# A change to a kernel

A Trainium2 kernel in raw Bass. Each change is traced through the code before it is run; then its result is given, and at the end why.

## The inputs

From the reference program:

~~~python
D_MODEL = 1024
BATCH = 1
SEQ = 256
DEPTH = 2
CHUNK = 64
EPS = 1e-6
NEG_LARGE = -1e30
N_MOD = 6
GLA_HEADS = 4
GLA_DK = 64
GLA_DV = 128
GLA_GATE_RANK = 16
GLA_GATE_NORMALIZER = 16.0
SWA_Q_HEADS = 8
SWA_KV_HEADS = 2
SWA_HEAD_DIM = 64
SWA_WINDOW_CHUNKS = 2
HGRN_HEADS = 4
HGRN_DK = 128
HGRN_DV = 128
N_BRANCHES = 3
BRANCH_WIDTH = 512
D_FF = 2816
N_EXPERTS = 8
TOP_K = 2
D_FF_EXPERT = 3584
MOE_BLOCK = 128
IN_SPLITS = (
    GLA_HEADS * GLA_DK, GLA_HEADS * GLA_DK, GLA_HEADS * GLA_DV, GLA_HEADS * GLA_DV, GLA_GATE_RANK,
    SWA_Q_HEADS * SWA_HEAD_DIM, SWA_KV_HEADS * SWA_HEAD_DIM, SWA_KV_HEADS * SWA_HEAD_DIM,
    HGRN_HEADS * HGRN_DK, HGRN_HEADS * HGRN_DK, HGRN_HEADS * HGRN_DV, HGRN_HEADS * HGRN_DV,
)
D_IN = sum(IN_SPLITS)
kernel_name = 'hybrid_gla_swa_hgrn2_moe_adaln'
_drawn_inputs = setup_inputs
def setup_inputs(seed: int = 0) -> dict:
    key = jax.random.key(seed)
    ks = jax.random.split(key, 24)
    f32 = jnp.float32
    n_dense = (DEPTH + 1) // 2
    n_moe = DEPTH // 2
    def nrm(k, shape, fan_in):
        return jax.random.normal(k, shape, f32) * (fan_in ** -0.5)
    def rnd(k, shape, scale):
        return jax.random.normal(k, shape, f32) * scale
    return {
        'x': jax.random.normal(ks[0], (BATCH, SEQ, D_MODEL), f32),
        'c': jax.random.normal(ks[1], (BATCH, D_MODEL), f32),
        'w_mod': nrm(ks[2], (DEPTH, D_MODEL, N_MOD * D_MODEL), D_MODEL) * 0.5,
        'b_mod': rnd(ks[3], (DEPTH, N_MOD * D_MODEL), 0.02),
        'norm_g': 1.0 + rnd(ks[4], (DEPTH, 4, D_MODEL), 0.05),
        'w_in': nrm(ks[5], (DEPTH, D_MODEL, D_IN), D_MODEL),
        'gla_w_gate': nrm(ks[6], (DEPTH, GLA_GATE_RANK, GLA_HEADS * GLA_DK), GLA_GATE_RANK),
        'gla_b_gate': rnd(ks[7], (DEPTH, GLA_HEADS * GLA_DK), 0.1),
        'gla_norm_g': 1.0 + rnd(ks[8], (DEPTH, GLA_DV), 0.05),
        'swa_sinks': rnd(ks[9], (DEPTH, SWA_Q_HEADS), 1.0),
        'hgrn_lb': rnd(ks[10], (DEPTH, HGRN_HEADS * HGRN_DK), 1.0),
        'hgrn_norm_g': 1.0 + rnd(ks[11], (DEPTH, HGRN_DV), 0.05),
        'w_branch': nrm(ks[12], (DEPTH, N_BRANCHES, BRANCH_WIDTH, D_MODEL), BRANCH_WIDTH),
        'w_merge': nrm(ks[13], (DEPTH, D_MODEL, N_BRANCHES * D_MODEL), D_MODEL),
        'b_merge': rnd(ks[14], (DEPTH, N_BRANCHES * D_MODEL), 0.1),
        'w_out': nrm(ks[15], (DEPTH, D_MODEL, D_MODEL), D_MODEL),
        'ffn_w_gate': nrm(ks[16], (n_dense, D_MODEL, D_FF), D_MODEL),
        'ffn_w_up': nrm(ks[17], (n_dense, D_MODEL, D_FF), D_MODEL),
        'ffn_w_down': nrm(ks[18], (n_dense, D_FF, D_MODEL), D_FF),
        'moe_router': nrm(ks[19], (n_moe, D_MODEL, N_EXPERTS), D_MODEL),
        'moe_w_gate': nrm(ks[20], (n_moe, N_EXPERTS, D_MODEL, D_FF_EXPERT), D_MODEL),
        'moe_w_up': nrm(ks[21], (n_moe, N_EXPERTS, D_MODEL, D_FF_EXPERT), D_MODEL),
        'moe_w_down': nrm(ks[22], (n_moe, N_EXPERTS, D_FF_EXPERT, D_MODEL), D_FF_EXPERT),
    }
def setup_inputs(seed=0):
    import zlib
    import numpy as np
    out = dict(_drawn_inputs(seed))
    spreads = {}
    factors = {}
    for name, (base, spread) in spreads.items():
        noise = np.random.default_rng([zlib.crc32(name.encode()), seed]).standard_normal(out[name].shape)
        drawn = base * np.exp(spread * noise) if base else spread * noise
        out[name] = jnp.asarray(drawn.astype(out[name].dtype))
    for name, factor in factors.items():
        out[name] = (out[name] * factor).astype(out[name].dtype)
    return out
~~~

## The kernel

This version passes the check below. Parts that the changes do not touch are left out, as marked.

~~~python
from contextlib import ExitStack
import concourse.bass as bass
from concourse import mybir
F32 = mybir.dt.float32
F32R = mybir.dt.float32r
BF16 = mybir.dt.bfloat16
I32 = mybir.dt.int32
ALU = mybir.AluOpType
ACT = mybir.ActivationFunctionType
AX = mybir.AxisListType
P = 128
D = 1024
KD = D // P
SEQ = 256
NT = SEQ // P
DEPTH = 2
EPS = 1e-6
D_IN = 4368
D_FF = 2816
D_FFE = 3584
N_EXP = 8
ITEMS = 12
MAX_OVER = 3
FF = 256
N = 512
RING = 3
GQ, GK, GV, GG, GLR, SQ, SK, SV, HQ, HF, HI, HG = 0, 256, 512, 1024, 1536, 1552, 2064, 2192, 2320, 2832, 3344, 3856
W_IN_CHUNKS = [(HF, 512), (HQ, 512), (GQ, 512), (None, 272), (SQ, 512), (GV, 512), (HI, 512), (GG, 512), (HG, 512)]
N_WIN = len(W_IN_CHUNKS)
N_MERGE = 6
MIX_UNITS = 2 * (N_WIN + N_MERGE + 2) + 6
FFN_STEPS = D_FF // FF
MOE_STEPS = D_FFE // FF
U_FFN = MIX_UNITS
U_MIX1 = MIX_UNITS + 3 * FFN_STEPS
U_MOE = U_MIX1 + MIX_UNITS
R_BMOD, R_NORM, R_MERGE, N_ROWS = 0, 24, 40, 52
T_ID, T_ARG = 0, 128
T_F32 = 128 + 9 * 128
B_MASK, B_DIST, B_TRI, B_IOTA, B_ONES, B_ZERO = 0, 1024, 1408, 1536, 1664, 1792
T_BF16 = 1920
N_LEVELS = 7
NEVER = 1e33
class Chain:
    def __init__(self, eng, sem, base=0):
        self.eng, self.sem, self.n, self.base = eng, sem, 0, base
    def link(self, ins):
        self.n += 1
        ins.then_inc(self.sem, 1)
        self.eng.wait_ge(self.sem, self.base + self.n)
class Unit:
    def __init__(self, s, d=0):
        self.s, self.d, self.slot = s, d, s % RING
        self.number = 3 * d + s
        self.landed = 32 * (d + s // RING + 1)
def program(nc, a, out):
    with ExitStack() as ctx:
        def sb(name, shape, dt=F32):
            return ctx.enter_context(nc.sbuf_tensor(name, shape, dt))
        def sem(name):
            return ctx.enter_context(nc.semaphore(name))
        ring = sb("ring", [P, RING, 2048])
# ... lines 63 to 71 left out
        tb = sb("tb", [P, T_BF16], BF16)
        rows = sb("rows", [N_ROWS, N])
        row_cols = sb("row_cols", [P, 4, N_ROWS])
        ones = sb("ones", [P, 1])
        gate_w = sb("gate_w", [17, DEPTH, 256])
        glr_t = sb("glr_t", [17, SEQ])
        head_gain = sb("head_gain", [P, 2 * P])
        sinks = sb("sinks", [P, DEPTH * 8])
        c_rows = sb("c_rows", [KD, P])
        c_col = sb("c_col", [P, KD])
# ... lines 82 to 110 left out
        def tiles(ap, w):
            return ap.rearrange("p (t w) -> p t w", w=w)
# ... lines 113 to 116 left out
        mod_ring = work[:, 0:2048].rearrange("p (s n) -> p s n", n=N)
        mod_acc = work[:, 2048:3072].rearrange("p (s n) -> p s n", n=N)
# ... lines 119 to 129 left out
        ps = ctx.enter_context(nc.psum_tensor("ps", [P, 8, N], F32))
        def banks(i, k=1):
            return ps[:, i:i + k, :].rearrange("p b n -> p (b n)")
        s_const = sem("constants_landed")
        s_rows = sem("rows_landed")
        s_c = sem("c_landed")
        s_par = sem("head_parameters_landed")
# ... lines 137 to 142 left out
        s_unit = [sem(f"unit_landed{i}") for i in range(RING)]
# ... lines 144 to 146 left out
        s_mod = [sem(f"mod_landed{i}") for i in range(4)]
        s_macc = sem("mod_accumulated")
        s_mps = sem("mod_summed")
# ... lines 150 to 214 left out
        s_gat = sem("gathered")
# ... lines 216 to 224 left out
        def w_src(ap, col, width, k0):
            return ap.rearrange("(k p) n -> p k n", p=P)[:, k0:k0 + 4, col:col + width]
        def load(sp, u, parts):
            if u.d is not 0 or u.s >= RING:
                sp.wait_ge(s_lo, u.number - (RING - 1))
            for dst, src in parts:
                sp.dma_start(dst, src).then_inc(s_unit[u.slot], 16)
        def load_plain(sp, u, ap, col, width, k0):
            dst = ring[:, u.slot, :].rearrange("p (k n) -> p k n", n=N)
            src = w_src(ap, col, width, k0)
            load(sp, u, [(dst[:, 0:2, 0:width], src[:, 0:2, :]), (dst[:, 2:4, 0:width], src[:, 2:4, :])])
# ... lines 236 to 246 left out
        def load_down(sp, u, down, e, j):
            dst = ring[:, u.slot, :].rearrange("p (k n) -> p k n", n=D)
            view = down.rearrange("e (r p) n -> e p r n", p=P)
            parts = []
            for k in range(2):
                src = view[bass.ds(e, 1), :, bass.ds(j * 2 + k, 1), :]
                parts.append((dst[:, k, :], src.rearrange("o p k n -> (o p) (k n)")))
            load(sp, u, parts)
# ... lines 255 to 257 left out
        def split_hi(act, u, width=None):
            act.wait_ge(s_unit[u.slot], u.landed)
            if u.d is not 0 or u.s >= RING:
                act.wait_ge(s_used, u.number - (RING - 1))
            nc.scalar.activation(unit_view(w_hi, u, width), unit_view(ring, u, width), ACT.Copy).then_inc(s_hi, 1)
        def split_lo(dve, u, width=None):
            dve.wait_ge(s_hi, u.number + 1)
            nc.vector.tensor_tensor(unit_view(w_lo, u, width), unit_view(ring, u, width),
                                    unit_view(w_hi, u, width).bitcast(F32), ALU.subtract).then_inc(s_lo, 1)
# ... lines 267 to 270 left out
            def __init__(self, eng, split):
                self.eng, self.split, self.n = eng, split, 0
            def upto(self, n, end):
                while self.n < min(n, end):
                    self.split(self.eng, Unit(self.n), narrow(self.n))
                    self.n += 1
        def product(pe, u, left, acc, width, first, last, k0=0, groups=NT):
# ... lines 278 to 290 left out
        G_LAYER = 4 + 11 + 6 + 4 + 4
        def group_bank(g):
            return banks(4 + g % 2)
        def swa_bank(h):
            return ps[:, 4 + h % 2, (h // 2) * 256:(h // 2) * 256 + 256]
        MOD_COLS1 = [0, 1, 2, 3, 6, 7, 8, 9]
        MOD = [(0, c) for c in range(12)] + [(1, c) for c in MOD_COLS1] + [(1, c) for c in (4, 5, 10, 11)]
        def mod_of_win(l, c):
            if l == 0:
                return 4 + c if c < 8 else None
            return 20 + c if c < 4 else None
        ARGS = [("G", p, t) for p in range(2) for t in range(NT)] + [("H", h, t) for h in range(4) for t in range(NT)]
        ROUNDS = [(i, j) for i, (kind, _, _) in enumerate(ARGS) for j in range(2 if kind == "G" else 1)]
        NA, NR = len(ARGS), len(ROUNDS)
        CROSS = [r for r, (i, _) in enumerate(ROUNDS) if ARGS[i][2] == 1]
        NX = len(CROSS)
        def rounds_before(i):
            return sum(1 for q, _ in ROUNDS if q < i)
# ... lines 309 to 325 left out
        BRANCHES = [1, 0, 2]
        block = ctx.enter_context(nc.Block())
        @block.sync
        def _(sp):
            def mix_units(l, base):
                u = base
                for col, width in W_IN_CHUNKS:
                    for k0 in (0, 4):
                        if col is None:
                            load_misc(sp, Unit(u), a["w_in"][l], k0)
                        else:
                            load_plain(sp, Unit(u), a["w_in"][l], col, width, k0)
                        u += 1
                for m in range(N_MERGE):
                    for k0 in (0, 4):
                        load_plain(sp, Unit(u), a["w_merge"][l], m * N, N, k0)
                        u += 1
                for b in BRANCHES:
                    for n in range(2):
                        load_plain(sp, Unit(u), a["w_branch"][l, b], n * N, N, 0)
                        u += 1
                for n in range(2):
                    for k0 in (0, 4):
                        load_plain(sp, Unit(u), a["w_out"][l], n * N, N, k0)
                        u += 1
            def ff_units(base, d0, gate, up, down, e, steps):
                load_up(sp, Unit(base, d0), gate, up, e, 0, 0)
                load_up(sp, Unit(base + 1, d0), gate, up, e, 0, 4)
                with sp.Fori(0, steps - 1) as i:
                    load_up(sp, Unit(base + 2, d0 + i), gate, up, e, i + 1, 0)
                    load_up(sp, Unit(base + 3, d0 + i), gate, up, e, i + 1, 4)
                    load_down(sp, Unit(base + 4, d0 + i), down, e, i)
                load_down(sp, Unit(base + 2, d0 + (steps - 1)), down, e, steps - 1)
            sp.dma_start(c_rows[:], a["c"].rearrange("b (k p) -> (b k) p", p=P)).then_inc(s_c, 16)
            sp.dma_start(tf[:], a["table_f32"]).then_inc(s_const, 16)
            sp.dma_start(rows[0:24, :], a["b_mod"].rearrange("l (c n) -> (l c) n", n=N)).then_inc(s_rows, 16)
            sp.dma_start(rows[24:40, :], a["norm_g"].rearrange("l i (h n) -> (l i h) n", n=N)).then_inc(s_rows, 16)
            sp.dma_start(rows[40:52, :], a["b_merge"].rearrange("l (m n) -> (l m) n", n=N)).then_inc(s_rows, 16)
            sp.dma_start(x.rearrange("p (t d) -> p t d", d=D), a["x"].rearrange("b (t p) d -> (b p) t d", p=P)) \
                .then_inc(s_xin, 16)
            sp.dma_start(tb[:], a["table_bf16"]).then_inc(s_const, 16)
            sp.dma_start(gate_w[0:16, :, :], a["gla_w_gate"].rearrange("l r n -> r l n")).then_inc(s_par, 16)
            sp.dma_start(gate_w[16:17, :, :], a["gla_b_gate"].rearrange("l n -> (l n)").unsqueeze(0)
                         .rearrange("o (l n) -> o l n", n=256)).then_inc(s_par, 16)
            sp.dma_start(glr_t[16:17, :], a["ones_row"]).then_inc(s_par, 16)
            sp.dma_start(sinks[:], a["swa_sinks"].rearrange("l h -> (l h)").unsqueeze(0).to_broadcast([P, 16])) \
                .then_inc(s_par, 16)
            sp.wait_ge(s_macc, 16)
            mix_units(0, 0)
            ff_units(U_FFN, 0, a["ffn_w_gate"], a["ffn_w_up"], a["ffn_w_down"], 0, FFN_STEPS)
            mix_units(1, U_MIX1)
# ... lines 377 to 391 left out
        def _(pool):
            def mod_load(q, l, col, first=False):
                for k in range(KD):
                    s = k % 4
                    if not (first and k < 4):
                        pool.wait_ge(s_macc, 8 * q + (k - 3))
                    pool.dma_start(mod_ring[:, s, :], a["w_mod"][l, k * P:k * P + P, bass.ds(col, N)]) \
                        .then_inc(s_mod[s], 16)
            nc.gpsimd.memset(ones[:], 1.0).then_inc(s_const, 1)
            for q in range(4):
                mod_load(q, 0, q * N, first=(q == 0))
            for l in range(DEPTH):
                if l == 1:
                    pool.wait_ge(s_heads, 2)
# ... lines 406 to 412 left out
                for c in range(N_WIN):
                    q = mod_of_win(l, c)
                    if q is not None:
                        mod_load(q, l, MOD[q][1] * N)
                for i, (kind, n, t) in enumerate(ARGS):
                    pool.wait_ge(s_exp, l * NA + i + 1)
                    if i == 0:
# ... lines 420 to 428 left out
                    nc.gpsimd.tensor_tensor(kv[:, t:t + 7, :], ev[:, t:t + 7, :],
                                            key[:, None, :].to_broadcast([P, 7, P]), ALU.mult).then_inc(s_ke, 1)
                pool.wait_ge(s_heads, 2 * l + 2)
                if l == 1:
# ... lines 433 to 448 left out
        def _(act):
# ... lines 450 to 472 left out
            def ff(base, d0, f0, steps, nt, first=None, early=(), behind=None):
                def silu(j, used):
                    act.wait_ge(s_used, used)
                    act.wait_ge(s_fact, f0 + j)
                    nc.scalar.activation(silu_buf.rearrange("p (t n) -> p t n", n=FF)[:, 0:nt, :], ps[:, 0:nt, 0:FF],
                                         ACT.Silu).then_inc(s_fsilu, 1)
                def act_hi(j):
                    act.wait_ge(s_ftr, f0 + j + 1)
                    w = 2 * nt * P
                    nc.scalar.activation(a_hi[:, 0:w], banks(2)[:, 0:w], ACT.Copy).then_inc(s_fhi, 1)
                def step(j, used):
                    split_hi(act, Unit(base + 2, d0 + j))
                    silu(j, used)
                    split_hi(act, Unit(base + 3, d0 + j))
                    act_hi(j)
                    split_hi(act, Unit(base + 4, d0 + j))
                split_hi(act, Unit(base, d0))
                split_hi(act, Unit(base + 1, d0))
                if first:
                    first()
                for j, extra in enumerate(early or (None,)):
                    step(j, Unit(base + 2, d0).number if j == 0 else Unit(base + 1, d0 + j).number)
                    if extra:
                        extra()
                with act.Fori(len(early) or 1, steps - 1) as j:
                    step(j, Unit(base + 1, d0 + j).number)
                last = steps - 1
                silu(last, Unit(base + 1, d0 + last).number)
                if behind:
                    behind()
                act_hi(last)
                split_hi(act, Unit(base + 2, d0 + last))
            act.wait_ge(s_tr, 1)
            nc.scalar.activation(c_col[:], banks(4)[:, 0:KD], ACT.Silu).then_inc(s_cs, 1)
            for l in range(DEPTH):
                base = l * U_MIX1
# ... lines 509 to 675 left out
            def hg_hi(n):
                act.wait_ge(s_hg, n)
                nc.scalar.activation(x_hi[:, 0:1024], hg_tmp, ACT.Copy).then_inc(s_hghi, 1)
            act.wait_ge(s_ids, 1)
            items = act.value_load(ids[0:1, 0:1], min_val=0, max_val=MAX_OVER) + N_EXP
            hg_hi(1)
            act.wait_ge(s_yzero, 1)
            def result(n):
                act.wait_ge(s_used, Unit(U_MOE, n * MOE_STEPS).number)
                nc.scalar.activation(y_sb, banks(4, 2), ACT.Copy).then_inc(s_ysb, 1)
            with act.Fori(0, items) as it:
                def weights():
                    act.wait_ge(s_selt, it + 1)
                    nc.scalar.activation(sel_t, banks(3)[:, 0:2 * P], ACT.Copy).then_inc(s_selc, 1)
                ff(U_MOE, it * MOE_STEPS, it * MOE_STEPS + FFN_STEPS, MOE_STEPS, 1,
                   first=lambda: result(it), early=(None, None, weights),
                   behind=lambda: hg_hi(it + 2))
            result(items)
            act.wait_ge(s_yadd, items * 2 + 2)
# ... lines 695 to 698 left out
        def _(dve):
            ch = Chain(dve, s_dch)
            sp_ = Splits(dve, split_lo)
            v = nc.vector
            def mod_acc_chunk(q):
                if not (isinstance(q, int) and q == 0):
                    dve.wait_ge(s_mps, q)
                acc = mod_acc[:, 0, :]
                for k in range(KD):
                    s = k % 4
                    dve.wait_ge(s_mod[s], 16 * (2 * q + k // 4 + 1))
                    if k == 0:
                        v.tensor_scalar(acc, mod_ring[:, s, :], c_col[:, 0:1], None, ALU.mult).then_inc(s_macc, 1)
                    else:
                        dve.wait_ge(s_macc, 8 * q + k)
                        v.scalar_tensor_tensor(out=acc, in0=mod_ring[:, s, :], scalar=c_col[:, k:k + 1], in1=acc,
                                               op0=ALU.mult, op1=ALU.add).then_inc(s_macc, 1)
            def mod_take_col(q, index, bank=6):
                dve.wait_ge(s_mps, q + 1)
                v.tensor_copy(index, banks(bank)[:, 0:4].rearrange("p (o j) -> p o j", o=1)).then_inc(s_mev, 1)
            def mod_take(q):
                l, c = MOD[q]
                if c in (4, 5, 10, 11):
                    at = (c // 6) * D + (c % 2) * N
                    dve.wait_ge(s_mps, q + 1)
                    ch.link(v.tensor_copy(g_rows[:, at:at + N], banks(7)))
                    v.tensor_tensor(g_rows[:, at:at + N], banks(6), g_rows[:, at:at + N], ALU.mult).then_inc(s_mev, 1)
                else:
                    mod_take_col(q, mod_col[:, l * 12 + c:l * 12 + c + 1, :])
# ... lines 728 to 784 left out
            def ff(base, d0, f0, steps, nt, mod_steps=0, first=None, early=(), behind=None):
                def mult(j):
                    dve.wait_ge(s_fsilu, f0 + j + 1)
                    s3 = silu_buf.rearrange("p (t n) -> p t n", n=FF)[:, 0:nt, :]
                    a3 = act_buf.rearrange("p (t n) -> p t n", n=FF)[:, 0:nt, :]
                    v.tensor_tensor(a3, s3, ps[:, 0:nt, FF:2 * FF], ALU.mult).then_inc(s_fact, 1)
                def act_lo(j):
                    dve.wait_ge(s_fhi, f0 + j + 1)
                    w = 2 * nt * P
                    v.tensor_tensor(a_lo[:, 0:w], banks(2)[:, 0:w], a_hi[:, 0:w].bitcast(F32), ALU.subtract) \
                        .then_inc(s_flo, 1)
                def step(j):
                    split_lo(dve, Unit(base + 2, d0 + j))
                    mult(j)
                    split_lo(dve, Unit(base + 3, d0 + j))
                    act_lo(j)
                    split_lo(dve, Unit(base + 4, d0 + j))
                split_lo(dve, Unit(base, d0))
                split_lo(dve, Unit(base + 1, d0))
                if first:
                    first()
                if mod_steps:
                    with dve.Fori(0, mod_steps) as j:
                        mod_acc_chunk(j + 12)
                        step(j)
                        mod_take_col(j + 12, mod_col[:, bass.ds(j + (j // 4) * 2 + 12, 1), :], 3)
                    with dve.Fori(mod_steps, steps - 1) as j:
                        step(j)
                else:
                    for j, extra in enumerate(early):
                        step(j)
                        extra()
                    with dve.Fori(len(early), steps - 1) as j:
                        step(j)
                last = steps - 1
                mult(last)
                if behind:
                    behind()
                act_lo(last)
                split_lo(dve, Unit(base + 2, d0 + last))
            dve.wait_ge(s_tr, 2)
            v.tensor_copy(row_cols[:].rearrange("p j r -> p (j r)"), banks(5)[:, 0:4 * N_ROWS]).then_inc(s_free, 1)
            dve.wait_ge(s_cs, 1)
            dve.wait_ge(s_free, 1)
            for q in range(4):
                mod_acc_chunk(q)
                mod_take(q)
            for l in range(DEPTH):
                base = l * U_MIX1
                end = base + MIX_UNITS
# ... lines 835 to 864 left out
                for c in range(N_WIN + 1):
# ... lines 866 to 900 left out
                        ch.link(v.scalar_tensor_tensor(out=log_a, in0=group_bank(gw + 10), scalar=0.0,
                                                       in1=stage_q[:, 0:512], op0=ALU.min, op1=ALU.subtract))
                        v.tensor_scalar(log_a, log_a, 1.0 / 16.0, None, ALU.mult).then_inc(s_free, 1)
                    q = mod_of_win(l, c - 1)
                    if c > 0 and q is not None:
                        mod_take(q)
                    sp_.upto(base + 2 * c + 4, end)
                    q = mod_of_win(l, c) if c < N_WIN else None
                    if q is not None:
                        mod_acc_chunk(q)
                dve.wait_ge(s_par, 16 * 4)
                dve.wait_ge(s_gain, 32 * (l + 1))
                def swa_max(i):
                    g, t = i // 2, i % 2
                    w = P * (t + 1)
                    dve.wait_ge(s_ss, 4 * l + i + 1)
                    dist = tb[:, B_DIST + P * t:B_DIST + P * t + w]
                    for h in range(4):
                        slope = 2.0 ** -(4 * g + h + 1)
                        ins = v.scalar_tensor_tensor(out=e_buf[:, h * 256:h * 256 + w], in0=dist, scalar=-slope,
                                                     in1=swa_bank(h)[:, 0:w], op0=ALU.mult, op1=ALU.add)
                    ins.then_inc(s_sst, 1)
                    dve.wait_ge(s_sst, 4 * l + i + 1)
                    sink = sinks[:, l * 8 + 4 * g:l * 8 + 4 * g + 4]
                    ch.link(v.tensor_reduce(soft[:, 0, :], e_buf.rearrange("p (h w) -> p h w", w=256)[:, :, 0:w],
                                            AX.X, ALU.max))
                    ch.link(v.tensor_tensor(soft[:, 0, :], soft[:, 0, :], sink, ALU.max))
                    ch.link(v.tensor_scalar(soft[:, 1, :], soft[:, 0, :], -1.0, None, ALU.mult))
                    v.tensor_tensor(soft[:, 2, :], sink, soft[:, 0, :], ALU.subtract).then_inc(s_nm, 1)
# ... lines 930 to 1103 left out
            def current(i):
                mch.link(v.tensor_copy(cur[:, 0:2].rearrange("p (o t) -> p o t", o=1), pos_items[:, bass.ds(i, 1), :]))
                mch.link(v.tensor_copy(cur[:, 2:4].rearrange("p (o t) -> p o t", o=1), w_items[:, bass.ds(i, 1), :]))
            def select():
                for t in range(NT):
                    ins = v.tensor_scalar(sel[:, t * P:t * P + P], iota, cur[:, t:t + 1], None, ALU.is_equal)
                ins.then_inc(s_sel, 1)
            def gathered(n):
                dve.wait_ge(s_gat, n)
                for k in range(KD):
                    ins = v.tensor_scalar(hg_tmp[:, k * P:k * P + P], banks(6, 2)[:, k * P:k * P + P],
                                          s_col[:, k:k + 1], b_col[:, k:k + 1], ALU.mult, ALU.add)
                ins.then_inc(s_hg, 1)
            def gathered_low(n):
                dve.wait_ge(s_hghi, n)
                v.tensor_tensor(x_lo[:, 0:1024], hg_tmp, x_hi[:, 0:1024].bitcast(F32), ALU.subtract) \
                    .then_inc(s_hglo, 1)
            def add_rows(n, t, bank):
                dve.wait_ge(s_scat, 2 * n + t + 1)
                y = y_acc[:, t * D:t * D + D]
                v.tensor_tensor(y, y, banks(bank, 2), ALU.add).then_inc(s_yadd, 1)
# ... lines 1125 to 1130 left out
            with dve.Fori(0, items) as it:
                mch.base = it * 2
                def first():
                    for t in range(NT):
                        ins = v.tensor_scalar(sel_w[:, t * P:t * P + P], iota, cur[:, t:t + 1], cur[:, 2 + t:3 + t],
                                              ALU.is_equal, ALU.mult)
                    ins.then_inc(s_selw, 1)
                    dve.wait_ge(s_selw, it + 1)
                    current(it + 1)
                    select()
                ff(U_MOE, it * MOE_STEPS, it * MOE_STEPS + FFN_STEPS, MOE_STEPS, 1, first=first,
                   early=(lambda: add_rows(it, 0, 6), lambda: add_rows(it, 1, 6), lambda: gathered(it + 2)),
                   behind=lambda: gathered_low(it + 2))
            add_rows(items, 0, 6)
            add_rows(items, 1, 4)
# ... lines 1146 to 1148 left out
        def _(pe):
            t_ = nc.tensor
            def row(r):
                return ident[0:N_ROWS, r:r + 1].to_broadcast([N_ROWS, P])
            def mod_sum_col(q, bank=6):
                pe.wait_ge(s_macc, 8 * q + 8)
                if not (isinstance(q, int) and q == 0):
                    pe.wait_ge(s_mev, q)
                for j in range(4):
                    mm = t_.matmul(banks(bank)[:, j:j + 1], mod_acc[:, 0, j * P:j * P + P], ones[:], start=True, stop=True)
                mm.then_inc(s_mps, 1)
            def mod_sum(q):
                l, c = MOD[q]
                if c not in (4, 5, 10, 11):
                    mod_sum_col(q)
                    return
                pe.wait_ge(s_mev, q)
                gain = R_NORM + (l * 4 + (1 if c < 6 else 3)) * 2 + c % 2
                t_.matmul(banks(7), row(gain), rows[:], start=True, stop=True)
                t_.matmul(banks(6), row(R_BMOD + 12 * l + c), rows[:], start=True, stop=False)
                pe.wait_ge(s_macc, 8 * q + 8)
                t_.matmul(banks(6), ones[:].to_broadcast([P, P]), mod_acc[:, 0, :], start=False, stop=True) \
                    .then_inc(s_mps, 1)
            def turn_group(g, blocks):
                if g >= 3:
                    pe.wait_ge(s_free, g - 2)
                for i, src in enumerate(blocks):
                    mm = t_.transpose(group_bank(g)[:, i * P:i * P + P], src, ident)
                mm.then_inc(s_tr, 1)
# ... lines 1178 to 1182 left out
            def stage_groups(g, stage, width=N):
                for i in range(width // 256):
                    turn_group(g + i, [stage[:, t * N + k * P:t * N + k * P + P] for k in (2 * i, 2 * i + 1)
                                       for t in range(NT)])
            def ff(base, d0, f0, steps, nt, left, mod_steps=0, first=None, early=()):
                def up(j, u0, u1):
                    pe.wait_ge(s_fact, f0 + j)
                    acc = [ps[:, t, :] for t in range(nt)]
                    product(pe, u0, left, acc, N, True, False, 0, nt)
                    product(pe, u1, left, acc, N, False, True, 4, nt)
                def turn(j):
                    pe.wait_ge(s_fact, f0 + j + 1)
                    pe.wait_ge(s_flo, f0 + j)
                    for k in range(2):
                        for t in range(nt):
                            at = (k * nt + t) * P
                            mm = t_.transpose(banks(2)[:, at:at + P], act_buf[:, t * FF + k * P:t * FF + k * P + P], ident)
                    mm.then_inc(s_ftr, 1)
                def down(j, u):
                    pe.wait_ge(s_flo, f0 + j + 1)
                    pe.wait_ge(s_lo, u.number + 1)
                    wh = w_hi[:, u.slot, :].rearrange("p (k n) -> p k n", n=D)
                    wl = w_lo[:, u.slot, :].rearrange("p (k n) -> p k n", n=D)
                    for k in range(2):
                        for t in range(nt):
                            at = (k * nt + t) * P
                            hi, lo = a_hi[:, at:at + P], a_lo[:, at:at + P]
                            for n in range(2):
                                for lhs, rhs in ((hi, wh), (hi, wl), (lo, wh)):
                                    mm = t_.matmul(ps[:, 4 + 2 * t + n, :], lhs, rhs[:, k, n * N:n * N + N],
                                                   start=False, stop=False, skip_group_check=True)
                    mm.then_inc(s_used, 1)
                up(0, Unit(base, d0), Unit(base + 1, d0))
                if first:
                    first()
                for b in range(4, 4 + 2 * nt):
                    t_.matmul(ps[:, b, :], tb[:, B_ZERO:B_ZERO + P], tb[:, B_MASK:B_MASK + N], start=True, stop=False,
                              skip_group_check=True)
                turn(0)
                def step(j, extra=None):
                    up(j + 1, Unit(base + 2, d0 + j), Unit(base + 3, d0 + j))
                    down(j, Unit(base + 4, d0 + j))
                    if extra:
                        extra()
                    turn(j + 1)
                if mod_steps:
                    with pe.Fori(0, mod_steps) as j:
                        mod_sum_col(j + 12, 3)
                        step(j)
                    with pe.Fori(mod_steps, steps - 1) as j:
                        step(j)
                else:
                    for j, extra in enumerate(early):
                        step(j, extra)
                    with pe.Fori(len(early), steps - 1) as j:
                        step(j)
                down(steps - 1, Unit(base + 2, d0 + (steps - 1)))
            pe.wait_ge(s_const, 33)
            pe.wait_ge(s_c, 16)
            t_.transpose(banks(4)[:, 0:KD], c_rows[:], ident[0:KD, 0:KD]).then_inc(s_tr, 1)
            pe.wait_ge(s_rows, 48)
            for j in range(4):
                mm = t_.transpose(banks(5)[:, j * N_ROWS:j * N_ROWS + N_ROWS], rows[:, j * P:j * P + P],
                                  ident[0:N_ROWS, 0:N_ROWS])
            mm.then_inc(s_tr, 1)
            for q in range(4):
                mod_sum(q)
            for l in range(DEPTH):
                base = l * U_MIX1
# ... lines 1252 to 1257 left out
                for c in range(N_WIN):
# ... lines 1259 to 1281 left out
                    if c == 5:
                        pe.wait_ge(s_eva, 30 * l + 10)
                        stage_groups(gw + 8, stage_f)
                        if l == 0:
                            pe.wait_ge(s_par, 16 * 4)
                        pe.wait_ge(s_free, gw + 10 - 2)
                        for t in range(NT):
                            mm = t_.matmul(group_bank(gw + 10)[:, t * 256:t * 256 + 256], glr_t[:, t * P:t * P + P],
                                           gate_w[:, l, :], start=True, stop=True)
                        mm.then_inc(s_tr, 1)
                    q = mod_of_win(l, c)
                    if q is not None:
                        mod_sum(q)
                def merge(k):
                    m = k // 2
                    if k % 2 == 0:
                        pe.wait_ge(s_eva, 30 * l + 2 * (N_WIN + m))
                        for t in range(NT):
                            t_.matmul(ps[:, t, :], row(R_MERGE + 6 * l + m), rows[:], start=True, stop=False,
                                      skip_group_check=True)
                    product(pe, Unit(base + 2 * N_WIN + k), model_left, [ps[:, t, :] for t in range(NT)], N,
                            False, k % 2 == 1, 4 * (k % 2))
# ... lines 1304 to 1458 left out
            t_.matmul(banks(7)[:, 8:16], tri, m1, start=False, stop=True)
            t_.matmul(banks(7)[:, 16:24], one, m0, start=True, stop=False)
            t_.matmul(banks(7)[:, 16:24], one, m1, start=False, stop=True).then_inc(s_pos, 1)
            def gather(n):
                pe.wait_ge(s_sel, n)
                for k in range(KD):
                    for t in range(NT):
                        mm = t_.matmul(banks(6, 2)[:, k * P:k * P + P], xhat[:, t * D + k * P:t * D + k * P + P],
                                       sel[:, t * P:t * P + P], start=t == 0, stop=t == NT - 1)
                mm.then_inc(s_gat, 1)
            def item_left(k, t):
                return x_hi[:, k * P:k * P + P], x_lo[:, k * P:k * P + P]
            pe.wait_ge(s_ids, 1)
            items = pe.value_load(ids[0:1, 0:1], min_val=0, max_val=MAX_OVER) + N_EXP
            gather(1)
            for h in range(2):
                mm = t_.matmul(ps[:, 4 + h, :], tb[:, B_ZERO:B_ZERO + P], tb[:, B_MASK:B_MASK + N], start=True, stop=True)
            mm.then_inc(s_yzero, 1)
            def scatter(n, t, bank):
                for h in range(2):
                    mm = t_.matmul(ps[:, bank + h, :], sel_t[:, t * P:t * P + P], y_sb[:, h * N:h * N + N],
                                   start=True, stop=True)
                mm.then_inc(s_scat, 1)
            with pe.Fori(0, items) as it:
                def first():
                    pe.wait_ge(s_ysb, it + 1)
                    pe.wait_ge(s_selc, it + 1)
                    scatter(it, 0, 6)
                def second():
                    pe.wait_ge(s_yadd, 2 * it + 1)
                    scatter(it, 1, 6)
                def third():
                    pe.wait_ge(s_selw, it + 1)
                    for t in range(NT):
                        mm = t_.transpose(banks(3)[:, t * P:t * P + P], sel_w[:, t * P:t * P + P], ident)
                    mm.then_inc(s_selt, 1)
                    pe.wait_ge(s_yadd, 2 * it + 2)
                    gather(it + 2)
                pe.wait_ge(s_hglo, it + 1)
                ff(U_MOE, it * MOE_STEPS, it * MOE_STEPS + FFN_STEPS, MOE_STEPS, 1, item_left, first=first,
                   early=(second, third, None))
            pe.wait_ge(s_ysb, items + 1)
            pe.wait_ge(s_selc, items + 1)
            scatter(items, 0, 6)
            scatter(items, 1, 4)
_INS = ['x', 'c', 'w_mod', 'b_mod', 'norm_g', 'w_in', 'gla_w_gate', 'gla_b_gate', 'gla_norm_g', 'swa_sinks', 'hgrn_lb',
# ... lines 1505 to 1511 left out
        half = P >> (v + 1)
# ... lines 1513 to 1527 left out
def kernel(**inputs):
# ... lines 1529 to 1536 left out
    for name, arr in given.items():
        arrays[f"in_{name}_dram"] = arr
        args[name] = nc.dram_tensor(f"in_{name}_dram", arr.shape, _mybir.dt.from_np(arr.dtype),
                                    kind="ExternalInput").ap()
    out = nc.dram_tensor("out_0_dram", (1, SEQ, D), _mybir.dt.float32, kind="ExternalOutput").ap()
# ... lines 1542 to 1545 left out
~~~

## The check

Each version is built for the chip and then run in the instruction-level simulator with its race detector on. The run must end, and the outputs must be finite and agree with the reference within bounds. A version can fail by a data race, a semaphore race, a deadlock, NaN or inf, wrong values, a read of memory that it has not written, or a refusal by the build. The simulator fills memory that was never written with NaN and refuses most reads of bytes that still belong to an earlier tile. The race detector takes semaphore waits and drains, with what follows from them, as order. Queue order serves between TensorE's matmuls and transposes, except in the row-tile case below; on another engine it does not order a compute instruction's write after an earlier compute instruction's read, whatever the distance. It also counts as data races, when nothing orders them, two engines on one PSUM bank and 32-partition quadrant, reads included; two matmuls from different row tiles of one tiling mode into one bank and quadrant; and two Pool instructions in which different Q7 cores both read or both write the same 16 partitions, the cores being counted from each operand's start partition. A wait on an engine's compute instruction covers its earlier compute instructions. Most reads of SBUF or PSUM bytes last written under another tensor's name are refused, padding included.

## Change 1, to the kernel above

~~~diff
--- before.py
+++ after.py
@@ -40,6 +40,8 @@
 B_MASK, B_DIST, B_TRI, B_IOTA, B_ONES, B_ZERO = 0, 1024, 1408, 1536, 1664, 1792
 T_BF16 = 1920
 N_LEVELS = 7
+FIRST_MOD = 4
+MOD_UNITS = 2 * FIRST_MOD
 NEVER = 1e33
 class Chain:
     def __init__(self, eng, sem, base=0):
@@ -50,9 +52,9 @@
         self.eng.wait_ge(self.sem, self.base + self.n)
 class Unit:
     def __init__(self, s, d=0):
-        self.s, self.d, self.slot = s, d, s % RING
+        self.s, self.d, self.slot = s, d, (s + MOD_UNITS) % RING
         self.number = 3 * d + s
-        self.landed = 32 * (d + s // RING + 1)
+        self.landed = 32 * (d + (s + MOD_UNITS) // RING + 1)
 def program(nc, a, out):
     with ExitStack() as ctx:
         def sb(name, shape, dt=F32):
@@ -73,6 +75,7 @@
         rows = sb("rows", [N_ROWS, N])
         row_cols = sb("row_cols", [P, 4, N_ROWS])
         ones = sb("ones", [P, 1])
+        warm = sb("warm", [P, 1])
         gate_w = sb("gate_w", [17, DEPTH, 256])
         glr_t = sb("glr_t", [17, SEQ])
         head_gain = sb("head_gain", [P, 2 * P])
@@ -227,6 +230,8 @@
         def load(sp, u, parts):
             if u.d is not 0 or u.s >= RING:
                 sp.wait_ge(s_lo, u.number - (RING - 1))
+            elif u.s + MOD_UNITS >= RING:
+                sp.wait_ge(s_macc, 4 * (u.s + MOD_UNITS - (RING - 1)))
             for dst, src in parts:
                 sp.dma_start(dst, src).then_inc(s_unit[u.slot], 16)
         def load_plain(sp, u, ap, col, width, k0):
@@ -356,21 +361,26 @@
                     load_up(sp, Unit(base + 3, d0 + i), gate, up, e, i + 1, 4)
                     load_down(sp, Unit(base + 4, d0 + i), down, e, i)
                 load_down(sp, Unit(base + 2, d0 + (steps - 1)), down, e, steps - 1)
+            def mod_unit(m):
+                load_plain(sp, Unit(m - MOD_UNITS), a["w_mod"][0], MOD[m // 2][1] * N, N, 4 * (m % 2))
             sp.dma_start(c_rows[:], a["c"].rearrange("b (k p) -> (b k) p", p=P)).then_inc(s_c, 16)
             sp.dma_start(tf[:], a["table_f32"]).then_inc(s_const, 16)
             sp.dma_start(rows[0:24, :], a["b_mod"].rearrange("l (c n) -> (l c) n", n=N)).then_inc(s_rows, 16)
             sp.dma_start(rows[24:40, :], a["norm_g"].rearrange("l i (h n) -> (l i h) n", n=N)).then_inc(s_rows, 16)
             sp.dma_start(rows[40:52, :], a["b_merge"].rearrange("l (m n) -> (l m) n", n=N)).then_inc(s_rows, 16)
+            for u in range(RING):
+                mod_unit(u)
             sp.dma_start(x.rearrange("p (t d) -> p t d", d=D), a["x"].rearrange("b (t p) d -> (b p) t d", p=P)) \
                 .then_inc(s_xin, 16)
-            sp.dma_start(tb[:], a["table_bf16"]).then_inc(s_const, 16)
+            sp.dma_start(tb[:], a["table_bf16"]).then_inc(s_par, 16)
             sp.dma_start(gate_w[0:16, :, :], a["gla_w_gate"].rearrange("l r n -> r l n")).then_inc(s_par, 16)
             sp.dma_start(gate_w[16:17, :, :], a["gla_b_gate"].rearrange("l n -> (l n)").unsqueeze(0)
                          .rearrange("o (l n) -> o l n", n=256)).then_inc(s_par, 16)
             sp.dma_start(glr_t[16:17, :], a["ones_row"]).then_inc(s_par, 16)
             sp.dma_start(sinks[:], a["swa_sinks"].rearrange("l h -> (l h)").unsqueeze(0).to_broadcast([P, 16])) \
                 .then_inc(s_par, 16)
-            sp.wait_ge(s_macc, 16)
+            for u in range(RING, MOD_UNITS):
+                mod_unit(u)
             mix_units(0, 0)
             ff_units(U_FFN, 0, a["ffn_w_gate"], a["ffn_w_up"], a["ffn_w_down"], 0, FFN_STEPS)
             mix_units(1, U_MIX1)
@@ -398,8 +408,6 @@
                     pool.dma_start(mod_ring[:, s, :], a["w_mod"][l, k * P:k * P + P, bass.ds(col, N)]) \
                         .then_inc(s_mod[s], 16)
             nc.gpsimd.memset(ones[:], 1.0).then_inc(s_const, 1)
-            for q in range(4):
-                mod_load(q, 0, q * N, first=(q == 0))
             for l in range(DEPTH):
                 if l == 1:
                     pool.wait_ge(s_heads, 2)
@@ -413,7 +421,7 @@
                 for c in range(N_WIN):
                     q = mod_of_win(l, c)
                     if q is not None:
-                        mod_load(q, l, MOD[q][1] * N)
+                        mod_load(q, l, MOD[q][1] * N, first=q == FIRST_MOD)
                 for i, (kind, n, t) in enumerate(ARGS):
                     pool.wait_ge(s_exp, l * NA + i + 1)
                     if i == 0:
@@ -497,11 +505,11 @@
                 with act.Fori(len(early) or 1, steps - 1) as j:
                     step(j, Unit(base + 1, d0 + j).number)
                 last = steps - 1
+                split_hi(act, Unit(base + 2, d0 + last))
                 silu(last, Unit(base + 1, d0 + last).number)
                 if behind:
                     behind()
                 act_hi(last)
-                split_hi(act, Unit(base + 2, d0 + last))
             act.wait_ge(s_tr, 1)
             nc.scalar.activation(c_col[:], banks(4)[:, 0:KD], ACT.Silu).then_inc(s_cs, 1)
             for l in range(DEPTH):
@@ -680,6 +688,7 @@
             items = act.value_load(ids[0:1, 0:1], min_val=0, max_val=MAX_OVER) + N_EXP
             hg_hi(1)
             act.wait_ge(s_yzero, 1)
+            nc.scalar.activation(warm[:], ones[:], ACT.Silu)
             def result(n):
                 act.wait_ge(s_used, Unit(U_MOE, n * MOE_STEPS).number)
                 nc.scalar.activation(y_sb, banks(4, 2), ACT.Copy).then_inc(s_ysb, 1)
@@ -688,7 +697,7 @@
                     act.wait_ge(s_selt, it + 1)
                     nc.scalar.activation(sel_t, banks(3)[:, 0:2 * P], ACT.Copy).then_inc(s_selc, 1)
                 ff(U_MOE, it * MOE_STEPS, it * MOE_STEPS + FFN_STEPS, MOE_STEPS, 1,
-                   first=lambda: result(it), early=(None, None, weights),
+                   first=lambda: result(it), early=(None, None, None, weights, None),
                    behind=lambda: hg_hi(it + 2))
             result(items)
             act.wait_ge(s_yadd, items * 2 + 2)
@@ -700,18 +709,26 @@
             ch = Chain(dve, s_dch)
             sp_ = Splits(dve, split_lo)
             v = nc.vector
-            def mod_acc_chunk(q):
-                if not (isinstance(q, int) and q == 0):
-                    dve.wait_ge(s_mps, q)
-                acc = mod_acc[:, 0, :]
-                for k in range(KD):
+            def mod_acc_half(q, half, slot=None):
+                static = isinstance(q, int)
+                if half == 0 and not (static and q < 2):
+                    dve.wait_ge(s_mps, q if not static or q == 20 else q - 1)
+                acc = mod_acc[:, q % 2 if slot is None else slot, :]
+                for k in range(4 * half, 4 * half + 4):
                     s = k % 4
-                    dve.wait_ge(s_mod[s], 16 * (2 * q + k // 4 + 1))
+                    if static and q < FIRST_MOD:
+                        u = Unit(2 * q + half - MOD_UNITS)
+                        if s == 0:
+                            dve.wait_ge(s_unit[u.slot], u.landed)
+                        src = ring[:, u.slot, s * N:s * N + N]
+                    else:
+                        dve.wait_ge(s_mod[s], 16 * (2 * q - 2 * FIRST_MOD + half + 1))
+                        src = mod_ring[:, s, :]
                     if k == 0:
-                        v.tensor_scalar(acc, mod_ring[:, s, :], c_col[:, 0:1], None, ALU.mult).then_inc(s_macc, 1)
+                        v.tensor_scalar(acc, src, c_col[:, 0:1], None, ALU.mult).then_inc(s_macc, 1)
                     else:
                         dve.wait_ge(s_macc, 8 * q + k)
-                        v.scalar_tensor_tensor(out=acc, in0=mod_ring[:, s, :], scalar=c_col[:, k:k + 1], in1=acc,
+                        v.scalar_tensor_tensor(out=acc, in0=src, scalar=c_col[:, k:k + 1], in1=acc,
                                                op0=ALU.mult, op1=ALU.add).then_inc(s_macc, 1)
             def mod_take_col(q, index, bank=6):
                 dve.wait_ge(s_mps, q + 1)
@@ -805,7 +822,8 @@
                     first()
                 if mod_steps:
                     with dve.Fori(0, mod_steps) as j:
-                        mod_acc_chunk(j + 12)
+                        mod_acc_half(j + 12, 0, 0)
+                        mod_acc_half(j + 12, 1, 0)
                         step(j)
                         mod_take_col(j + 12, mod_col[:, bass.ds(j + (j // 4) * 2 + 12, 1), :], 3)
                     with dve.Fori(mod_steps, steps - 1) as j:
@@ -813,22 +831,26 @@
                 else:
                     for j, extra in enumerate(early):
                         step(j)
-                        extra()
+                        if extra:
+                            extra()
                     with dve.Fori(len(early), steps - 1) as j:
                         step(j)
                 last = steps - 1
+                split_lo(dve, Unit(base + 2, d0 + last))
                 mult(last)
+                act_lo(last)
                 if behind:
                     behind()
-                act_lo(last)
-                split_lo(dve, Unit(base + 2, d0 + last))
             dve.wait_ge(s_tr, 2)
             v.tensor_copy(row_cols[:].rearrange("p j r -> p (j r)"), banks(5)[:, 0:4 * N_ROWS]).then_inc(s_free, 1)
             dve.wait_ge(s_cs, 1)
             dve.wait_ge(s_free, 1)
-            for q in range(4):
-                mod_acc_chunk(q)
-                mod_take(q)
+            for q in range(FIRST_MOD):
+                mod_acc_half(q, 0)
+                mod_acc_half(q, 1)
+                if q > 0:
+                    mod_take(q - 1)
+            mod_take(FIRST_MOD - 1)
             for l in range(DEPTH):
                 base = l * U_MIX1
                 end = base + MIX_UNITS
@@ -901,14 +923,15 @@
                         ch.link(v.scalar_tensor_tensor(out=log_a, in0=group_bank(gw + 10), scalar=0.0,
                                                        in1=stage_q[:, 0:512], op0=ALU.min, op1=ALU.subtract))
                         v.tensor_scalar(log_a, log_a, 1.0 / 16.0, None, ALU.mult).then_inc(s_free, 1)
-                    q = mod_of_win(l, c - 1)
-                    if c > 0 and q is not None:
+                    q = mod_of_win(l, c - 2) if c > 1 else None
+                    if q is not None:
                         mod_take(q)
-                    sp_.upto(base + 2 * c + 4, end)
                     q = mod_of_win(l, c) if c < N_WIN else None
-                    if q is not None:
-                        mod_acc_chunk(q)
-                dve.wait_ge(s_par, 16 * 4)
+                    for half in range(2):
+                        sp_.upto(base + 2 * c + 3 + half, end)
+                        if q is not None:
+                            mod_acc_half(q, half)
+                dve.wait_ge(s_par, 16 * 5)
                 dve.wait_ge(s_gain, 32 * (l + 1))
                 def swa_max(i):
                     g, t = i // 2, i % 2
@@ -1139,7 +1162,8 @@
                     current(it + 1)
                     select()
                 ff(U_MOE, it * MOE_STEPS, it * MOE_STEPS + FFN_STEPS, MOE_STEPS, 1, first=first,
-                   early=(lambda: add_rows(it, 0, 6), lambda: add_rows(it, 1, 6), lambda: gathered(it + 2)),
+                   early=(lambda: add_rows(it, 0, 6), None, lambda: add_rows(it, 1, 6), None,
+                          lambda: gathered(it + 2)),
                    behind=lambda: gathered_low(it + 2))
             add_rows(items, 0, 6)
             add_rows(items, 1, 4)
@@ -1150,24 +1174,24 @@
             t_ = nc.tensor
             def row(r):
                 return ident[0:N_ROWS, r:r + 1].to_broadcast([N_ROWS, P])
-            def mod_sum_col(q, bank=6):
+            def mod_sum_col(q, bank=6, slot=0):
                 pe.wait_ge(s_macc, 8 * q + 8)
                 if not (isinstance(q, int) and q == 0):
                     pe.wait_ge(s_mev, q)
                 for j in range(4):
-                    mm = t_.matmul(banks(bank)[:, j:j + 1], mod_acc[:, 0, j * P:j * P + P], ones[:], start=True, stop=True)
+                    mm = t_.matmul(banks(bank)[:, j:j + 1], mod_acc[:, slot, j * P:j * P + P], ones[:], start=True, stop=True)
                 mm.then_inc(s_mps, 1)
             def mod_sum(q):
                 l, c = MOD[q]
                 if c not in (4, 5, 10, 11):
-                    mod_sum_col(q)
+                    mod_sum_col(q, slot=q % 2)
                     return
                 pe.wait_ge(s_mev, q)
                 gain = R_NORM + (l * 4 + (1 if c < 6 else 3)) * 2 + c % 2
                 t_.matmul(banks(7), row(gain), rows[:], start=True, stop=True)
                 t_.matmul(banks(6), row(R_BMOD + 12 * l + c), rows[:], start=True, stop=False)
                 pe.wait_ge(s_macc, 8 * q + 8)
-                t_.matmul(banks(6), ones[:].to_broadcast([P, P]), mod_acc[:, 0, :], start=False, stop=True) \
+                t_.matmul(banks(6), ones[:].to_broadcast([P, P]), mod_acc[:, q % 2, :], start=False, stop=True) \
                     .then_inc(s_mps, 1)
             def turn_group(g, blocks):
                 if g >= 3:
@@ -1237,7 +1261,7 @@
                     with pe.Fori(len(early), steps - 1) as j:
                         step(j)
                 down(steps - 1, Unit(base + 2, d0 + (steps - 1)))
-            pe.wait_ge(s_const, 33)
+            pe.wait_ge(s_const, 17)
             pe.wait_ge(s_c, 16)
             t_.transpose(banks(4)[:, 0:KD], c_rows[:], ident[0:KD, 0:KD]).then_inc(s_tr, 1)
             pe.wait_ge(s_rows, 48)
@@ -1245,7 +1269,7 @@
                 mm = t_.transpose(banks(5)[:, j * N_ROWS:j * N_ROWS + N_ROWS], rows[:, j * P:j * P + P],
                                   ident[0:N_ROWS, 0:N_ROWS])
             mm.then_inc(s_tr, 1)
-            for q in range(4):
+            for q in range(FIRST_MOD):
                 mod_sum(q)
             for l in range(DEPTH):
                 base = l * U_MIX1
@@ -1283,13 +1307,13 @@
                         pe.wait_ge(s_eva, 30 * l + 10)
                         stage_groups(gw + 8, stage_f)
                         if l == 0:
-                            pe.wait_ge(s_par, 16 * 4)
+                            pe.wait_ge(s_par, 16 * 5)
                         pe.wait_ge(s_free, gw + 10 - 2)
                         for t in range(NT):
                             mm = t_.matmul(group_bank(gw + 10)[:, t * 256:t * 256 + 256], glr_t[:, t * P:t * P + P],
                                            gate_w[:, l, :], start=True, stop=True)
                         mm.then_inc(s_tr, 1)
-                    q = mod_of_win(l, c)
+                    q = mod_of_win(l, c - 1) if c > 0 else None
                     if q is not None:
                         mod_sum(q)
                 def merge(k):
@@ -1459,18 +1483,20 @@
             t_.matmul(banks(7)[:, 8:16], tri, m1, start=False, stop=True)
             t_.matmul(banks(7)[:, 16:24], one, m0, start=True, stop=False)
             t_.matmul(banks(7)[:, 16:24], one, m1, start=False, stop=True).then_inc(s_pos, 1)
-            def gather(n):
+            def gather(n, half):
                 pe.wait_ge(s_sel, n)
-                for k in range(KD):
+                for k in range(4 * half, 4 * half + 4):
                     for t in range(NT):
                         mm = t_.matmul(banks(6, 2)[:, k * P:k * P + P], xhat[:, t * D + k * P:t * D + k * P + P],
                                        sel[:, t * P:t * P + P], start=t == 0, stop=t == NT - 1)
-                mm.then_inc(s_gat, 1)
+                if half:
+                    mm.then_inc(s_gat, 1)
             def item_left(k, t):
                 return x_hi[:, k * P:k * P + P], x_lo[:, k * P:k * P + P]
             pe.wait_ge(s_ids, 1)
             items = pe.value_load(ids[0:1, 0:1], min_val=0, max_val=MAX_OVER) + N_EXP
-            gather(1)
+            gather(1, 0)
+            gather(1, 1)
             for h in range(2):
                 mm = t_.matmul(ps[:, 4 + h, :], tb[:, B_ZERO:B_ZERO + P], tb[:, B_MASK:B_MASK + N], start=True, stop=True)
             mm.then_inc(s_yzero, 1)
@@ -1493,10 +1519,10 @@
                         mm = t_.transpose(banks(3)[:, t * P:t * P + P], sel_w[:, t * P:t * P + P], ident)
                     mm.then_inc(s_selt, 1)
                     pe.wait_ge(s_yadd, 2 * it + 2)
-                    gather(it + 2)
+                    gather(it + 2, 0)
                 pe.wait_ge(s_hglo, it + 1)
                 ff(U_MOE, it * MOE_STEPS, it * MOE_STEPS + FFN_STEPS, MOE_STEPS, 1, item_left, first=first,
-                   early=(second, third, None))
+                   early=(None, second, third, lambda: gather(it + 2, 1), None))
             pe.wait_ge(s_ysb, items + 1)
             pe.wait_ge(s_selc, items + 1)
             scatter(items, 0, 6)
~~~

### Trace

**Step 1. Hunks in order.**
- `FIRST_MOD` = 4 and `MOD_UNITS` = 8 are new.
- `Unit.slot` and `landed` are shifted by 8.
- `warm` [128,1] is new.
- `load` gains a wait on `s_macc`.
- SP loads eight mod units into `ring`, moves `tb` to `s_par`, and drops `wait_ge(s_macc, 16)`.
- Pool drops the loads for q = 0..3, and q = 4 becomes `first`.
- ACT `ff` does its last `split_hi` earlier. ACT gains a warm Silu, and `weights` moves to early step 3.
- DVE gets `mod_acc_half`, a reordered `ff` tail, later takes, split halves, and `s_par` 80.
- PE gets `mod_acc` slot `q % 2`, `s_const` 17, sums one window later, and a halved `gather` (banks 6 and 7).

**Step 2. Ring slots and counts.** For m = 0, s = -8, so the slot is 0 and `landed` is 32*(0+0+1) = 32. For m = 7, the slot is 1 and `landed` is 96 (m = 1, 4, 7). For s = 0, m = 8, the slot is 2 and `landed` is 96 (m = 2, 5, 8). For s = 1 the slot is 0 and `landed` is 128. `load_plain` raises 32 per unit, and each count matches. In loops `s` is static and d adds 32 per trip, as one slot revisit should. Bodies of `load_misc`, `load_up` and `product` are left out.

**Step 3. Can a load overwrite an unread mod unit?** The wait is `4 * (u.s + MOD_UNITS - (RING - 1))`. For m = 3 it is 4, and unit 0 is consumed by q = 0, k = 0..3. For m = 8 it is 24, and unit 5 ends at 24. For m = 10 it is 32, and unit 7 ends at 32. For s = 3 the old branch waits `s_lo` ≥ 1, which is the split of s = 0 in slot 2. Only DVE raises `s_macc`. Each slot is covered, and removing the wait for 16 exposes nothing in `ring`.

**Step 4. Does the start deadlock?** SP issues c, tf, rows and three mod units without a wait. PE needs `s_const` 17 (tf 16 plus memset 1, now the full printed total) and `s_c` 16. ACT makes `c_col` after `s_tr` 1. DVE needs `s_tr` 2, which needs `s_rows` 48, issued first. DVE then raises `s_macc` to 4 and SP goes on. Data check: unit 2q+half holds rows (4*half+s)*128 at column `MOD[q][1]*N`, and DVE reads `s * N:s * N + N` with `c_col[:, k]`. The wait at s == 0 covers both halves. The index is right.

**Step 5. `tb` landing.** It was under `s_const` 33 and is now one of five DMAs on `s_par`, with waits for 80. Printed readers: `dist` on DVE follows its wait for 80, and the PE uses of `B_ZERO` come after window 5's wait. `row` uses `ident`, loaded by tf. An earlier reader in omitted lines cannot be excluded, but none is printed.

**Step 6. Pool loads and `s_mod`.** For q = 4, k = 0..3 issue at once into `work[:, 0:2048]`. The removed q = 0 loads used the same bytes at the same early time. k = 4 waits for 32+1 = 33, the read of slot 0. DVE waits for 16*(8-8+0+1) = 16, then 32; q = 5 waits for 48 and 64. Dynamic q = 12 waits for 16*17, after eight q's of two loads per slot (256). The counts agree.

**Step 7. `mod_acc` slots.** q = 2 waits `s_mps` ≥ 1, so sum 0 has read slot 0. q = 3 waits for 2. q = 11 waits for 10, so sum 9 has read slot 1. Dynamic q = 12 waits for 12; q = 19 waits for 19. q = 20 waits for 20, because sum 19 read slot 0. q = 21 waits for 20 on slot 1, last read by sum 11. q = 22 waits for 21. Slot 1 is `work[:, 2560:3072]`, inside the declared `mod_acc` but not used by the mod path before; other views over `work` are left out.

**Step 8. Do takes and sums cross?** At the start DVE runs acc0, acc1, take0, acc2, take1, acc3, take2, take3. Sum 1 needs `s_mev` 1, and acc3 needs `s_mps` 2; both are reachable. In layer 0, PE window c (1..8) sums q = 3+c. That needs the accumulation from DVE pass c-1 and take 2+c from DVE pass c. Take 2+c needs the sum from PE window c-1. Middle, c = 4: PE sum 7 needs acc 7 (pass 3) and take 6 (pass 4), which needs sum 6 (window 3). Last: sum 11 at window 8 needs take 10 at pass 8; take 11 at pass 9 needs `s_mps` 12. In layer 1, sums 20..23 fall in windows 1..4 and takes in passes 2..5. No cycle appears in the printed lines.

**Step 9. Banks 6 and 7 held longer.** Take 11 now reads bank 6 in pass 9. Would a PE write to bank 6 after window 8 be ordered behind it? Work behind `swa_max` follows it in DVE order. The first args matmuls are left out, so their bank and wait cannot be read; this stays open.

**Step 10. Split halves.** Pass c splits unit 2c+2, accumulates half 0, splits unit 2c+3, then accumulates half 1. Unit 2c+3 needs `s_used` 2c+1, the product of unit 2c in window c, whose splits finished in pass c-1. Half 0 waits only on Pool loads, an older sum and DVE's own earlier accumulations. c = 0, c = 4 and c = 9 (units 20, 21) reach the same totals as before.

**Step 11. `ff` tail.** With L = steps-1, the last unit's number is 3(d0+L)+base+2. `split_hi` waits `s_used` ≥ 3(d0+L)+base, met by the first product of up(L). Silu then waits for one more. PE's up(L) needs the splits and the `mult` made in step L-1. DVE does `split_lo`, `mult`, `act_lo`, then `gathered_low`. `act_lo` needs `act_hi`, behind `hg_hi`, which needs `s_hg` from early step 4. `x_lo` is written after `mult`, whose silu saw up(L) complete. No cycle or overwrite follows.

**Step 12. MoE early steps.** PE first writes scatter 0 to banks 6 and 7, and DVE adds it after step 0. PE step 1 waits `s_yadd` 2it+1 and scatters 1; DVE adds after step 2. Could DVE step 2 need PE past its wait in `third`? Its last split needs `s_used` base+8 for it = 0, given by down(1) in PE step 1, and `act_lo(2)` needs turn(2), also in step 1. So 2it+2 arrives. PE then fills bank 6, and bank 7 in step 3, raising `s_gat` once; DVE waits after step 4. ACT reads bank 3 after step 3, with `s_selt` given in PE step 2. `sel` and `sel_w` are rewritten only after DVE saw `s_gat`. For the last item 14 steps leave the same order. Each gather column group is closed by t = 1 before the next start clears the bank's bits.

**Step 13. `warm`.** `ones` was written by the Pool memset; PE waited `s_const` 17 and ACT waited `s_tr` after it. Silu from SBUF to SBUF is legal, and nobody reads the result. It holds 4 bytes per partition; the SBUF total cannot be formed.

**Step 14. Weighing.** No printed line leads to a failure. The riskiest new access is the later double-buffered mod path. Reuse is closed by `dve.wait_ge(s_mps, q if not static or q == 20 else q - 1)`. What remains is hidden sharing of slot 1 or bank 6, which would be a data race. The forecast is a pass.

Verdict before the run: it passes the check (chance of passing: 79 in 100).

### Result

The version passed the check.

## Why change 1 passed

A near version deadlocked:

~~~text
DeadlockException: Deadlock detected!
simulate(): machine quiescent with 7 timeline(s) still parked — deadlock:
  Core 0: PE waits for SP, SP waits for DVE, DVE waits for PE.
  The program has branches, so an instruction said to be still to come may never run.
  Core 0: PE is stuck at I-4155 (EventSemaphore, just before kernel.py:1263): constants_landed (Sem100) is 17 and must be >= 33. SP I-79 (DMACopy, kernel.py:374) would add 16, but comes 14 instructions after I-61, where SP is stuck.
[cut]
~~~

From that version to this one (the hunks that bear on the fault; 2 others are left out):

~~~diff
--- before.py
+++ after.py
@@ -362,15 +362,16 @@
                     load_down(sp, Unit(base + 4, d0 + i), down, e, i)
                 load_down(sp, Unit(base + 2, d0 + (steps - 1)), down, e, steps - 1)
+            def mod_unit(m):
+                load_plain(sp, Unit(m - MOD_UNITS), a["w_mod"][0], MOD[m // 2][1] * N, N, 4 * (m % 2))
             sp.dma_start(c_rows[:], a["c"].rearrange("b (k p) -> (b k) p", p=P)).then_inc(s_c, 16)
             sp.dma_start(tf[:], a["table_f32"]).then_inc(s_const, 16)
-            for u in range(-MOD_UNITS, 0):
-                q, half = divmod(u + MOD_UNITS, 2)
-                load_plain(sp, Unit(u), a["w_mod"][0], MOD[q][1] * N, N, 4 * half)
             sp.dma_start(rows[0:24, :], a["b_mod"].rearrange("l (c n) -> (l c) n", n=N)).then_inc(s_rows, 16)
             sp.dma_start(rows[24:40, :], a["norm_g"].rearrange("l i (h n) -> (l i h) n", n=N)).then_inc(s_rows, 16)
             sp.dma_start(rows[40:52, :], a["b_merge"].rearrange("l (m n) -> (l m) n", n=N)).then_inc(s_rows, 16)
+            for u in range(RING):
+                mod_unit(u)
             sp.dma_start(x.rearrange("p (t d) -> p t d", d=D), a["x"].rearrange("b (t p) d -> (b p) t d", p=P)) \
                 .then_inc(s_xin, 16)
-            sp.dma_start(tb[:], a["table_bf16"]).then_inc(s_const, 16)
+            sp.dma_start(tb[:], a["table_bf16"]).then_inc(s_par, 16)
             sp.dma_start(gate_w[0:16, :, :], a["gla_w_gate"].rearrange("l r n -> r l n")).then_inc(s_par, 16)
             sp.dma_start(gate_w[16:17, :, :], a["gla_b_gate"].rearrange("l n -> (l n)").unsqueeze(0)
@@ -379,4 +380,6 @@
             sp.dma_start(sinks[:], a["swa_sinks"].rearrange("l h -> (l h)").unsqueeze(0).to_broadcast([P, 16])) \
                 .then_inc(s_par, 16)
+            for u in range(RING, MOD_UNITS):
+                mod_unit(u)
             mix_units(0, 0)
             ff_units(U_FFN, 0, a["ffn_w_gate"], a["ffn_w_up"], a["ffn_w_down"], 0, FFN_STEPS)
@@ -1259,5 +1262,5 @@
                         step(j)
                 down(steps - 1, Unit(base + 2, d0 + (steps - 1)))
-            pe.wait_ge(s_const, 33)
+            pe.wait_ge(s_const, 17)
             pe.wait_ge(s_c, 16)
             t_.transpose(banks(4)[:, 0:KD], c_rows[:], ident[0:KD, 0:KD]).then_inc(s_tr, 1)
~~~

The fragile place is SP's start. `load` now makes mod units wait on DVE: `sp.wait_ge(s_macc, 4 * (u.s + MOD_UNITS - (RING - 1)))` first applies to m = 3, for value 4. DVE reaches its first `s_macc` increment only after `s_tr` 2 and `s_cs` 1. PE's first two `s_tr` increments (one transpose of `c_rows`, then four of `rows`) need `c_rows`, `tf`, the memset and `s_rows` 48.

The passing version issues c, tf, all three `rows` DMAs and only `for u in range(RING): mod_unit(u)` before any wait. Units 3 to 7 come after every other start-up DMA.

The near version ran all eight mod units straight after `tf`. SP parked inside them on DVE, DVE on PE, and PE at `wait_ge(s_const, 33)` with 17. The missing 16 was `tb`, I-79, behind I-61 where SP was stuck. That is the message's cycle.

Lowering the wait to 17 alone would not have freed it (not run): `rows` was also behind the loop, so PE would stop at `s_rows` 48. With the new order, `tb` is issued before m = 3, so a wait for 33 could also be met (not run). Moving `tb` to `s_par` with 80 stops PE waiting for it so early. The rule comes from the code and the message: SP's stream is in order, and a parked wait holds back every later DMA.

The trace in hindsight. The forecast was right. Step 4 decided it: "SP issues c, tf, rows and three mod units without a wait", then `s_macc` 4 frees SP. Step 3's thresholds recount as 4, 24 and 32, step 6's as 33, 16 and 272 after 256, and step 12's `s_used` as base+8. One detail of step 8 is off: for c = 1, take 3 and sum 3 come from the start-up loops, not from DVE pass 1 and PE window 0, and this only makes them earlier. Steps 5, 7 and 9 left doubts on omitted lines: an early `tb` reader, other views over `work[:, 2560:3072]`, and bank 6 after window 8. The pass settles these for the simulator and race detector, not for the chip; the closing lines remain unprinted. Step 2 also left the load and product bodies open, and step 13 the SBUF total, which the build accepted.

To carry over. When loads on an in-order issuing queue gain a wait on a consumer, list every DMA that consumer chain needs before its first increment, and check that each is issued ahead of the first such wait.
